# A change to a kernel

A Trainium2 kernel in Tile. Each change is traced through the code before it is run; then its result is given, and at the end why.

## The inputs

From the reference program:

~~~python
D_MODEL = 1024
BATCH = 1
SEQ = 256
DEPTH = 2
HEAD_DIM = 64
ROPE_THETA = 10000.0
RET_HEADS = 4
RET_DK = 64
RET_DV = 64
RET_CHUNK = 128
SWA_Q_HEADS = 6
SWA_KV_HEADS = 2
SWA_WINDOW = 128
SWA_BLOCK = 128
MLA_HEADS = 6
MLA_Q_RANK = 384
MLA_KV_RANK = 256
MLA_NOPE = 64
MLA_ROPE = 32
MLA_V = 64
MLA_BLOCK = 128
RET_W = RET_HEADS * RET_DV
SWA_W = SWA_Q_HEADS * HEAD_DIM
MLA_W = MLA_HEADS * MLA_V
D_MIX = RET_W + SWA_W + MLA_W
IN_SIZES = (
    RET_HEADS * RET_DK,
    RET_HEADS * RET_DK,
    RET_W,
    RET_W,
    SWA_Q_HEADS * HEAD_DIM,
    SWA_KV_HEADS * HEAD_DIM,
    SWA_KV_HEADS * HEAD_DIM,
    MLA_Q_RANK,
    MLA_KV_RANK,
    MLA_ROPE,
)
IN_COLS = sum(IN_SIZES)
N_EXPERTS = 16
N_GROUPS = 4
EXPERTS_PER_GROUP = N_EXPERTS // N_GROUPS
TOP_K = 2
D_EXPERT = 256
DEEPNORM_ALPHA = (2 * DEPTH) ** 0.25
DEEPNORM_BETA = (8 * DEPTH) ** -0.25
LN_EPS = 1e-5
RMS_EPS = 1e-6
NEG_INF = -1e30
kernel_name = "hymba_style_ret_swa_mla_grouped_moe_deepnorm"
def setup_inputs(seed: int = 0) -> dict:
    key = jax.random.key(seed)
    ks = jax.random.split(key, 20)
    f32 = jnp.float32
    nrm = lambda k, shape, s: jax.random.normal(k, shape, f32) * s
    return {
        "x": nrm(ks[0], (BATCH, SEQ, D_MODEL), 1.0),
        "w_in": nrm(ks[1], (DEPTH, D_MODEL, IN_COLS), D_MODEL ** -0.5),
        "ret_gn_w": 1.0 + nrm(ks[2], (DEPTH, RET_W), 0.02),
        "swa_sinks": nrm(ks[3], (DEPTH, SWA_Q_HEADS), 0.5),
        "mla_q_norm_w": 1.0 + nrm(ks[4], (DEPTH, MLA_Q_RANK), 0.02),
        "mla_kv_norm_w": 1.0 + nrm(ks[5], (DEPTH, MLA_KV_RANK), 0.02),
        "mla_w_uq": nrm(ks[6], (DEPTH, MLA_Q_RANK, MLA_HEADS * (MLA_NOPE + MLA_ROPE)), MLA_Q_RANK ** -0.5),
        "mla_w_ukv": nrm(ks[7], (DEPTH, MLA_KV_RANK, MLA_HEADS * (MLA_NOPE + MLA_V)), MLA_KV_RANK ** -0.5),
        "w_out": nrm(ks[8], (DEPTH, D_MIX, D_MODEL), DEEPNORM_BETA * D_MIX ** -0.5),
        "ln1_g": 1.0 + nrm(ks[9], (DEPTH, D_MODEL), 0.02),
        "ln1_b": nrm(ks[10], (DEPTH, D_MODEL), 0.02),
        "router_w": nrm(ks[11], (D_MODEL, N_EXPERTS), D_MODEL ** -0.5),
        "router_bias": nrm(ks[12], (N_EXPERTS,), 0.01),
        "exp_w_gate_up": nrm(ks[13], (DEPTH, N_EXPERTS, D_MODEL, 2 * D_EXPERT), D_MODEL ** -0.5),
        "exp_w_down": nrm(ks[14], (DEPTH, N_EXPERTS, D_EXPERT, D_MODEL), DEEPNORM_BETA * D_EXPERT ** -0.5),
        "ln2_g": 1.0 + nrm(ks[15], (DEPTH, D_MODEL), 0.02),
        "ln2_b": nrm(ks[16], (DEPTH, D_MODEL), 0.02),
    }
def setup_inputs(seed=0):
    import zlib
    import numpy as np
    out = dict(_drawn_inputs(seed))
    spreads = {}
    factors = {'ret_gn_w': 8.0, 'swa_sinks': 8.0, 'mla_q_norm_w': 6.004, 'mla_kv_norm_w': 5.941}
    for name, (base, spread) in spreads.items():
        noise = np.random.default_rng([zlib.crc32(name.encode()), seed]).standard_normal(out[name].shape)
        drawn = base * np.exp(spread * noise) if base else spread * noise
        out[name] = __import__('jax').numpy.asarray(drawn.astype(out[name].dtype))
    for name, factor in factors.items():
        out[name] = (out[name] * factor).astype(out[name].dtype)
    return out
~~~

## The kernel

This version passes the check below.

~~~python
import math
from contextlib import ExitStack
import numpy as np
import concourse.bass as bass
import concourse.tile as tile
from concourse import mybir
from concourse._compat import with_exitstack
F32 = mybir.dt.float32
F32R = mybir.dt.float32r
BF = mybir.dt.bfloat16
I32 = mybir.dt.int32
AF = mybir.ActivationFunctionType
OP = mybir.AluOpType
AX = mybir.AxisListType
DEPTH, D, S, C = 2, 1024, 256, 2336
NE, F = 16, 256
ALPHA = (2 * DEPTH) ** 0.25
LN_EPS, RMS_EPS = 1e-5, 1e-6
NEG = -1e30
CAP = 32
BIG, PICK = 1e30, 2e30
MLA_SCALE = 96.0 ** -0.5
SWA_SCALE = 0.125
K_COSR, K_SINR, K_COSM, K_SINM = 0, 128, 256, 320
K_ID, K_CAUS, K_WIN, K_DEC, K_TRI, K_SLOT, K_RANK = 384, 512, 640, 896, 1920, 2048, 2080
K_N = 2112
def constants():
    f = np.float32
    out = np.zeros((128, K_N), f)
    def trig(d, oc, os):
        inv = f(10000.0) ** (-np.arange(0, d, 2, dtype=f) / f(d))
        for t in range(2):
            ang = (np.arange(128, dtype=f) + f(128 * t))[:, None] * inv.astype(f)[None, :]
            c, s = np.cos(ang).astype(f), np.sin(ang).astype(f)
            out[:, oc + t * d:oc + (t + 1) * d] = np.concatenate([c, c], 1)
            out[:, os + t * d:os + (t + 1) * d] = np.concatenate([-s, s], 1)
    trig(64, K_COSR, K_SINR)
    trig(32, K_COSM, K_SINM)
    i = np.arange(128)
    out[:, K_ID:K_ID + 128] = np.eye(128)
    out[:, K_CAUS:K_CAUS + 128] = np.where(i[None, :] <= i[:, None], 0, NEG)
    out[:, K_WIN:K_WIN + 128] = np.where(i[None, :] > i[:, None], 0, NEG)
    out[:, K_WIN + 128:K_WIN + 256] = out[:, K_CAUS:K_CAUS + 128]
    for h in range(4):
        lg = math.log(1.0 - 2.0 ** (-5.0 - h))
        rel = (i[None, :] - i[:, None]).astype(np.float64)
        o = K_DEC + 256 * h
        out[:, o:o + 128] = np.where(rel >= 0, np.exp(np.maximum(rel, 0) * lg), 0) * 0.125
        out[:, o + 128:o + 256] = np.exp((128 + rel) * lg) * 0.125
    out[:, K_TRI:K_TRI + 128] = (i[:, None] < i[None, :])
    out[:, K_SLOT:K_SLOT + 32] = np.arange(1, 33)
    out[:, K_RANK:K_RANK + 16] = BIG
    return out
class Arena:
    def __init__(self, n):
        self.segs = [[0, n, 0]]
        self.used = {}
        self.clock = 0
    def take(self, n, top=False):
        fit = [s for s in self.segs if s[1] >= n]
        if not fit:
            return None
        if top:
            s = max(fit, key=lambda s: s[0])
        else:
            low = [s for s in fit if s[0] < LOW]
            after = [s for s in low if s[0] >= self.clock]
            s = (after or low or fit)[0]
            self.clock = s[0] + n
        if top:
            off = s[0] + s[1] - n
        else:
            off = s[0]
            s[0] += n
        s[1] -= n
        if s[1] == 0:
            self.segs.remove(s)
        self.used[off] = n
        return off
    def give(self, off):
        n = self.used.pop(off)
        self.segs.append([off, n, 0])
        self.segs.sort()
        out = []
        for s in self.segs:
            if out and out[-1][0] + out[-1][1] == s[0]:
                out[-1][1] += s[1]
            else:
                out.append(s)
        self.segs = out
class Buf:
    def __init__(self, nc, base, arena, n, name, top=False):
        self.off = arena.take(n, top)
        assert self.off is not None, (name, n, arena.segs)
        self.nc, self.base, self.arena, self.n, self.name, self.t = nc, base, arena, n, name, {}
    def whole(self, dt):
        if dt not in self.t:
            w = 2 if dt == BF else 1
            h = self.nc.alloc_sbuf_tensor_at(self.name + {F32: "", F32R: "_r", BF: "_b"}[dt], [128, self.n * w], dt,
                                             offset=self.base + 4 * self.off)
            self.t[dt] = h.ap()
        return self.t[dt]
    @property
    def ap(self):
        return self.whole(F32)
    def v(self, a=0, b=None, *dims, r=False):
        p = self.whole(F32R if r else F32)[:, a:self.n if b is None else b]
        if len(dims) == 2:
            p = p.rearrange("p (a b) -> p a b", b=dims[1])
        elif len(dims) == 3:
            p = p.rearrange("p (a b c) -> p a b c", b=dims[1], c=dims[2])
        return p
    def part(self, a, b, dt):
        if (a, b, dt) not in self.t:
            h = self.nc.alloc_sbuf_tensor_at(f"{self.name}_{a}_{b}_{dt.name}", [128, b - a], dt,
                                             offset=self.base + 4 * (self.off + a))
            self.t[a, b, dt] = h.ap()
        return self.t[a, b, dt]
    def free(self):
        self.arena.give(self.off)
def f_(ap):
    return ap.bitcast(F32)
def dram(ap, off, dims):
    return bass.AP(tensor=ap.tensor, offset=ap.offset + off, ap=[list(d) for d in dims])
ARENA = 53200
UNIT = 4096
LOW = ARENA - 10 * UNIT
@with_exitstack
def hybrid_decoder_kernel(ctx: ExitStack, tc: tile.TileContext, x, w_in, ret_gn_w, swa_sinks,
                          mla_q_norm_w, mla_kv_norm_w, mla_w_uq, mla_w_ukv, w_out, ln1_g, ln1_b,
                          router_w, router_bias, exp_w_gate_up, exp_w_down, ln2_g, ln2_b, const, out,
                          probe=None):
    nc = tc.nc
    psum = ctx.enter_context(tc.tile_pool(name="ps", bufs=1, space=bass.MemoryType.PSUM))
    base = (nc.sbuf_base + 31) // 32 * 32
    nc.alloc_sbuf_tensor("slab", [128, ARENA], F32)
    P = psum.tile([128, 8, 512], F32, name="psum")
    arena = Arena(ARENA)
    nb = [0]
    def alloc(n, name, top=None):
        if top is None:
            top = n >= 4096
        nb[0] += 1
        return Buf(nc, base, arena, n, f"{name}_{nb[0]}", top)
    act, dve, pe, gp = nc.scalar, nc.vector, nc.tensor, nc.gpsimd
    def copy(e, o, i):
        if e is act:
            act.activation(o, i, AF.Copy)
        else:
            e.tensor_copy(o, i)
    hb = [None]
    Xb = alloc(2048, "x")
    X = Xb.v(0, None, 2, 1024)
    KB = alloc(K_N, "const")
    IDB = alloc(128, "ident")
    ident = IDB.ap
    nc.sync.dma_start(ident, const[:, K_ID:K_ID + 128])
    for t in range(2):
        nc.sync.dma_start(X[:, t], dram(x, 128 * t * D, [[D, 128], [1, D]]))
    def kc(o, n):
        return KB.v(o, o + n)
    def w_src(key):
        kind, l, i = key
        if kind == "in":
            c0, n = i
            return 8 * n, [(0, 8 * n, (8, n), dram(w_in, l * D * C + c0, [[C, 128], [128 * C, 8], [1, n]]))]
        if kind == "u":
            return 3264, [(0, 1728, (3, 576), dram(mla_w_uq, l * 384 * 576, [[576, 128], [128 * 576, 3], [1, 576]])),
                          (1728, 3264, (2, 768), dram(mla_w_ukv, l * 256 * 768, [[768, 128], [128 * 768, 2], [1, 768]]))]
        if kind == "out":
            return 4096, [(0, 4096, (4, 1024), dram(w_out, (l * D + 512 * i) * D, [[D, 128], [128 * D, 4], [1, D]]))]
        if kind == "gu":
            u, h = i
            o = (l * NE + 2 * u) * D * 2 * F + 512 * h * 2 * F
            return 4096, [(0, 4096, (2, 4, 512), dram(exp_w_gate_up, o, [[512, 128], [D * 512, 2], [128 * 512, 4], [1, 512]]))]
        o = (l * NE + 2 * i) * F * D
        return 4096, [(0, 4096, (2, 2, 1024), dram(exp_w_down, o, [[D, 128], [F * D, 2], [128 * D, 2], [1, D]]))]
    B3, B4, B2, B0, B1 = (1536, 512), (2048, 288), (1024, 512), (0, 512), (512, 512)
    stream = []
    for l in range(DEPTH):
        stream += [("in", l, B3), ("in", l, B4), ("u", l, 0), ("in", l, B2), ("in", l, B0), ("in", l, B1),
                   ("out", l, 0), ("out", l, 1)]
        for u in range(8):
            stream += [("gu", l, (u, 0)), ("gu", l, (u, 1)), ("dn", l, u)]
    stream.reverse()
    W = {}
    live = [0]
    limit = [2]
    def pump(n=None):
        if n is not None:
            limit[0] = n
        while stream and live[0] < limit[0] * UNIT:
            n, parts = w_src(stream[-1])
            key = stream.pop()
            b = alloc(UNIT, "w", True)
            live[0] += b.n
            for a, z, dims, src in parts:
                o = b.v(a, z, *dims)
                if key == ("in", 0, B3):
                    for k in range(0, 8, 2):
                        nc.sync.dma_start(o[:, k:k + 2], dram(src, 128 * C * k, [src.ap[0], [src.ap[1][0], 2], src.ap[2]]))
                elif len(dims) == 3:
                    for e in range(dims[0]):
                        nc.sync.dma_start(o[:, e], bass.AP(tensor=src.tensor, offset=src.offset + e * src.ap[1][0],
                                                           ap=[src.ap[0], src.ap[2], src.ap[3]]))
                else:
                    nc.sync.dma_start(o, src)
            W[key] = b
    def wfree(key):
        b = W.pop(key)
        live[0] -= b.n
        b.free()
        pump()
    W_need = lambda key: W[key]
    pump(2)
    nc.sync.dma_start(KB.ap, const)
    small = alloc(64, "small")
    rbias = small.v(0, 16)
    mhalf = small.v(16, 32)
    dve.memset(mhalf, -0.5)
    nc.scalar.dma_start(rbias, dram(router_bias, 0, [[0, 128], [1, NE]]))
    rwb = alloc(128, "router")
    rw = rwb.v(0, None, 8, 16)
    nc.scalar.dma_start(rw, dram(router_w, 0, [[NE, 128], [128 * NE, 8], [1, NE]]))
    par = alloc(64, "par")
    rows = alloc(1024, "rows")
    nrow = alloc(128, "nrow")
    gbA = alloc(2048, "gb")
    gnb = alloc(256, "gn")
    gnr = alloc(256, "gnr")
    hstep = [0]
    def hchunk(n):
        i = hstep[0] % 4
        hstep[0] += 1
        return hb[0].v(1024 * i, 1024 * i + n, r=True)
    trb = alloc(64, "tri")
    CM = alloc(256, "caus2")
    acc_i = [0]
    mis_i = [0]
    def acc():
        acc_i[0] += 1
        return (acc_i[0] - 1) % 4
    def mis():
        mis_i[0] += 1
        return 4 + (mis_i[0] - 1) % 4
    def transpose(o, i, n=128):
        pe.transpose(o, i, ident[:n, :n] if n != 128 else ident)
    def load_rows(l):
        for i, src in enumerate((ln1_g, ln1_b, ln2_g, ln2_b)):
            nc.scalar.dma_start(rows.ap[32 * i:32 * i + 1], dram(src, l * D, [[D, 1], [1, D]]))
        nc.scalar.dma_start(gnr.ap[0:1], dram(ret_gn_w, l * 256, [[256, 1], [1, 256]]))
    def norm_rows(i):
        for j in range(2):
            gp.partition_broadcast(gbA.v(1024 * j, 1024 * j + 1024), rows.ap[64 * i + 32 * j:64 * i + 32 * j + 1])
    st = alloc(384, "stats")
    st_i = [0]
    def stat(n):
        if st_i[0] + n > 384:
            st_i[0] = 0
        o = st_i[0]
        st_i[0] += n
        return st.v(o, o + n)
    def rstd(var, eps, n, scale=1.0):
        a, b = stat(n), stat(n)
        dve.tensor_scalar(a, var, scale, eps, op0=OP.mult, op1=OP.add)
        gp.tensor_tensor(b, a, mhalf[:, 0:n], op=OP.pow)
        return b
    lnst = alloc(24, "lnst").v(0, None, 2, 12)
    def ln_stats(t, j):
        dve.bn_stats(lnst[:, t, 6 * j:6 * j + 6], X[:, t, 512 * j:512 * j + 512])
    def layer_norm(t, gb):
        mv = stat(2)
        dve.bn_aggr(mv, lnst[:, t].rearrange("p (a b) -> p a b", b=6))
        rs = rstd(mv[:, 1:2], LN_EPS, 1)
        for j in range(2):
            z = X[:, t, 512 * j:512 * j + 512]
            dve.scalar_tensor_tensor(z, z, mv[:, 0:1], gb.v(512 * j, 512 * j + 512), op0=OP.subtract, op1=OP.mult)
            dve.scalar_tensor_tensor(z, z, rs, gb.v(1024 + 512 * j, 1536 + 512 * j), op0=OP.mult, op1=OP.add)
    def split_T(src_of, t, n_k, H, L, scale=None):
        tt = slice(128 * t, 128 * t + 128)
        for k0 in range(0, n_k, 4):
            m = min(4, n_k - k0)
            b = mis()
            for a in range(m):
                transpose(P[:, b, a * 128:a * 128 + 128], src_of(k0 + a))
            if scale is None:
                pv = P[:, b, :128 * m].rearrange("p (a b) -> p a b", b=128)
                act.activation(H[:, k0:k0 + m, tt], pv, AF.Copy)
                dve.tensor_sub(L[:, k0:k0 + m, tt], pv, f_(H[:, k0:k0 + m, tt]))
            else:
                for a in range(m):
                    pv = P[:, b, 128 * a:128 * a + 128]
                    sc = scale[:, k0 + a:k0 + a + 1]
                    act.activation(H[:, k0 + a, tt], pv, AF.Copy, scale=sc)
                    dve.scalar_tensor_tensor(L[:, k0 + a, tt], pv, sc, f_(H[:, k0 + a, tt]), op0=OP.mult, op1=OP.subtract)
    def split_w(b, o, n, h=None):
        h = hchunk(n) if h is None else h
        w, wl = b.v(o, o + n), b.part(o, o + n, F32R)
        act.activation(h, w, AF.Copy)
        dve.tensor_sub(wl, w, f_(h))
        return h, wl
    def mm3(o, xh, xl, wh, wl, first, last):
        pe.matmul(o, xh, wh, start=first, stop=False)
        pe.matmul(o, xh, wl, start=False, stop=False)
        pe.matmul(o, xl, wh, start=False, stop=last)
    def rope(o, i, cos, sin, nh, d):
        h = d // 2
        t2 = alloc(nh * d, "rope")
        tv = t2.v(0, None, nh, d)
        cb = cos[:, None, :].to_broadcast([128, nh, d])
        for s in range(2):
            dve.tensor_mul(tv[:, :, s * h:s * h + h], i[:, :, h - s * h:d - s * h],
                           sin[:, None, s * h:s * h + h].to_broadcast([128, nh, h]))
        dve.tensor_mul(o, i, cb)
        gp.tensor_tensor(o, o, tv, op=OP.add)
        t2.free()
    def mixers(l):
        hb[0] = alloc(4096, "h")
        XHL = alloc(4096, "xT")
        XH, XL = XHL.v(0, 2048, 8, 256, r=True), XHL.v(2048, 4096, 8, 256, r=True)
        for t in range(2):
            split_T(lambda k: X[:, t, 128 * k:128 * k + 128], t, 8, XH, XL)
        pump(5)
        gq, gkv, sink = par.v(0, 3), par.v(3, 5), par.v(8, 14)
        nc.scalar.dma_start(nrow.ap[0:3], dram(mla_q_norm_w, l * 384, [[128, 3], [1, 128]]))
        nc.scalar.dma_start(nrow.ap[3:5], dram(mla_kv_norm_w, l * 256, [[128, 2], [1, 128]]))
        b = mis()
        transpose(P[:, b, 0:5], nrow.ap[0:5], 5)
        copy(act, par.v(0, 5), P[:, b, 0:5])
        nc.scalar.dma_start(sink, dram(swa_sinks, l * 6, [[0, 128], [1, 6]]))
        sink8 = par.v(16, 22)
        gp.tensor_scalar(sink8, sink, 1.0 / SWA_SCALE, 1.0, op0=OP.mult, op1=OP.mult)
        load_rows(l)
        gp.partition_broadcast(gnb.ap, gnr.ap[0:1])
        norm_rows(0)
        def project(blk, evac):
            n = blk[1]
            b = W[("in", l, blk)]
            banks = [acc(), acc()]
            for k0 in range(0, 8, 2):
                h, lo = split_w(b, k0 * n, 2 * n)
                for k in (k0, k0 + 1):
                    wh, wl = (y[:, (k - k0) * n:(k - k0 + 1) * n] for y in (h, lo))
                    for t in range(2):
                        mm3(P[:, banks[t], :n], XH[:, k, 128 * t:128 * t + 128], XL[:, k, 128 * t:128 * t + 128],
                            wh, wl, k == 0, k == 7)
            for t in range(2):
                evac(t, P[:, banks[t], :n])
            wfree(("in", l, blk))
        def rms(t, p, n, dst):
            junk = alloc(n, "junk")
            ss = stat(1)
            act.activation(junk.ap, p, AF.Square, accum_out=ss)
            rs = rstd(ss, RMS_EPS, 1, 1.0 / n)
            act.activation(dst, p, AF.Copy, scale=rs)
            junk.free()
        SV = alloc(256, "sv")
        sv = SV.v(0, None, 2, 128)
        CQ = alloc(768, "cq")
        cq = CQ.v(0, None, 2, 384)
        CKV = alloc(512, "ckv")
        ckv = CKV.v(0, None, 2, 256)
        KPE = alloc(64, "kpe")
        kpe = KPE.v(0, None, 2, 32)
        def ev3(t, p):
            copy(dve, sv[:, t], p[:, 0:128])
            rms(t, p[:, 128:512], 384, cq[:, t])
        def ev4(t, p):
            rms(t, p[:, 0:256], 256, ckv[:, t])
            rope(kpe[:, t:t + 1], p[:, 256:288][:, None, :], kc(K_COSM + 32 * t, 32), kc(K_SINM + 32 * t, 32), 1, 32)
        project(B3, ev3)
        project(B4, ev4)
        CT = alloc(2560, "cT")
        cqH, cqL = CT.v(0, 768, 3, 256, r=True), CT.v(768, 1536, 3, 256, r=True)
        ckH, ckL = CT.v(1536, 2048, 2, 256, r=True), CT.v(2048, 2560, 2, 256, r=True)
        for t in range(2):
            split_T(lambda k: cq[:, t, 128 * k:128 * k + 128], t, 3, cqH, cqL, gq)
            split_T(lambda k: ckv[:, t, 128 * k:128 * k + 128], t, 2, ckH, ckL, gkv)
        CQ.free()
        CKV.free()
        SQK = alloc(1024, "sqk")
        sqk = SQK.v(0, None, 2, 512)
        project(B2, lambda t, p: copy(act if t else dve, sqk[:, t], p))
        wu = W[("u", l, 0)]
        Q = alloc(1152, "mq")
        q = Q.ap.rearrange("p (t h d) -> p t h d", t=2, h=6)
        K = alloc(1152, "mk")
        k_ = K.ap.rearrange("p (t h d) -> p t h d", t=2, h=6)
        V = alloc(768, "mv")
        v = V.ap.rearrange("p (t h d) -> p t h d", t=2, h=6)
        uqs = [split_w(wu, 576 * i, 576) for i in range(3)]
        for t in range(2):
            for hf in range(2):
                b = mis()
                for i in range(3):
                    mm3(P[:, b, :288], cqH[:, i, 128 * t:128 * t + 128], cqL[:, i, 128 * t:128 * t + 128],
                        uqs[i][0][:, 288 * hf:288 * hf + 288], uqs[i][1][:, 288 * hf:288 * hf + 288], i == 0, i == 2)
                pv = P[:, b, :288].rearrange("p (h d) -> p h d", d=96)
                act.activation(q[:, t, 3 * hf:3 * hf + 3, 0:64], pv[:, :, 0:64], AF.Copy)
                rope(q[:, t, 3 * hf:3 * hf + 3, 64:96], pv[:, :, 64:96], kc(K_COSM + 32 * t, 32),
                     kc(K_SINM + 32 * t, 32), 3, 32)
        uks = [split_w(wu, 1728 + 768 * i, 768) for i in range(2)]
        for t in range(2):
            for hf in range(2):
                b = mis()
                for i in range(2):
                    mm3(P[:, b, :384], ckH[:, i, 128 * t:128 * t + 128], ckL[:, i, 128 * t:128 * t + 128],
                        uks[i][0][:, 384 * hf:384 * hf + 384], uks[i][1][:, 384 * hf:384 * hf + 384], i == 0, i == 1)
                pv = P[:, b, :384].rearrange("p (h d) -> p h d", d=128)
                act.activation(k_[:, t, 3 * hf:3 * hf + 3, 0:64], pv[:, :, 0:64], AF.Copy)
                dve.tensor_copy(v[:, t, 3 * hf:3 * hf + 3, :], pv[:, :, 64:128])
            gp.tensor_copy(k_[:, t, :, 64:96], kpe[:, t][:, None, :].to_broadcast([128, 6, 32]))
        CT.free()
        wfree(("u", l, 0))
        KPE.free()
        QT = alloc(1536, "qT")
        qT = QT.v(0, None, 6, 256)
        KT = alloc(1536, "kT")
        kT = KT.v(0, None, 6, 256)
        for h0 in range(0, 6, 2):
            for src, dst, e in ((q, qT, act), (k_, kT, dve)):
                b = mis()
                for a in range(2):
                    for t in range(2):
                        transpose(P[:96, b, (2 * a + t) * 128:(2 * a + t + 1) * 128], src[:, t, h0 + a])
                copy(e, dst[:96, h0:h0 + 2], P[:96, b].rearrange("p (a b) -> p a b", b=256))
        Q.free()
        K.free()
        MIX = alloc(4096, "mixT")
        mH, mL = MIX.v(0, 2048, 8, 256, r=True), MIX.v(2048, 4096, 8, 256, r=True)
        def attend(kcix, s0, s1, banks, mask1, scale, vof, snk=None):
            sb = [alloc(384, "p0"), alloc(384, "p1")]
            pts = [alloc(384, "pt0"), alloc(384, "pt1")]
            mx, nb, sm, rc, es = (stat(4) for _ in range(5))
            part = ((0, 128), (128, 384))
            for u in range(2):
                init = -3.0e38 if snk is None else sink8[:, snk + u:snk + u + 1]
                for t, (a, z) in enumerate(part):
                    c = 2 * u + t
                    dve.tensor_tensor_reduce(out=sb[u].v(a, z), in0=(s0, s1)[t][u],
                                             in1=mask1 if t else kc(K_CAUS, 128), scale=1.0, scalar=init,
                                             op0=OP.add, op1=OP.max, accum_out=mx[:, c:c + 1])
                dve.tensor_scalar(nb[:, 2 * u:2 * u + 2], mx[:, 2 * u:2 * u + 2], -scale, None, op0=OP.mult)
                for t, (a, z) in enumerate(part):
                    c = 2 * u + t
                    act.activation(sb[u].v(a, z), sb[u].v(a, z), AF.Exp, bias=nb[:, c:c + 1], scale=scale,
                                   accum_out=sm[:, c:c + 1])
            if snk is not None:
                dve.tensor_tensor(es.rearrange("p (u t) -> p u t", t=2), nb.rearrange("p (u t) -> p u t", t=2),
                                  sink[:, snk:snk + 2][:, :, None].to_broadcast([128, 2, 2]), op=OP.add)
                act.activation(es, es, AF.Exp)
                dve.tensor_add(sm, sm, es)
            dve.reciprocal(rc, sm)
            for u in range(2):
                for t, (a, z) in enumerate(part):
                    dve.tensor_scalar(sb[u].v(a, z), sb[u].v(a, z), rc[:, 2 * u + t:2 * u + t + 1], None, op0=OP.mult)
                for i in range(3):
                    transpose(P[:, banks[u], 128 * i:128 * i + 128], sb[u].v(128 * i, 128 * i + 128))
                copy(act if u else dve, pts[u].ap, P[:, banks[u], :384])
            b = banks[0]
            for u in range(2):
                pe.matmul(P[64 * u:64 * u + 64, b, 0:256], vof(u, 0), pts[u].v(0, 256), start=True, stop=False,
                          skip_group_check=True)
            for u in range(2):
                pe.matmul(P[64 * u:64 * u + 64, b, 128:256], vof(u, 1), pts[u].v(256, 384), start=False, stop=True,
                          skip_group_check=True)
            act.activation(mH[:, kcix], P[:, b, 0:256], AF.Copy)
            dve.tensor_sub(mL[:, kcix], P[:, b, 0:256], f_(mH[:, kcix]))
            for x_ in sb + pts:
                x_.free()
        def latent(pr):
            banks = [mis(), mis()]
            for u in range(2):
                h, b = 2 * pr + u, banks[u]
                pe.matmul(P[:, b, 0:128], qT[:96, h, 0:128], kT[:96, h, 0:128], start=True, stop=True)
                pe.matmul(P[:, b, 128:384], qT[:96, h, 128:256], kT[:96, h, :], start=True, stop=True)
            attend(5 + pr, [P[:, b, 0:128] for b in banks], [P[:, b, 128:384] for b in banks], banks, CM.ap, MLA_SCALE,
                   lambda u, t: v[:, t, 2 * pr + u, :])
        def window(pr):
            banks = [mis(), mis()]
            kvs = [(2 * pr + u) // 3 for u in range(2)]
            for t in range(2):
                n = 128 * (t + 1)
                kk = kvv[:, 2 * kvs[0]:2 * kvs[0] + 2, 0:n] if kvs[0] == kvs[1] else kvv[:, 0:4:3, 0:n]
                pe.matmul(P[:, banks[t], 0:2 * n], sqT[:, pr, 128 * t:128 * t + 128], kk, start=True, stop=True)
            attend(2 + pr, [P[:, banks[0], 128 * u:128 * u + 128] for u in range(2)],
                   [P[:, banks[1], 256 * u:256 * u + 256] for u in range(2)], banks, kc(K_WIN, 256), SWA_SCALE,
                   lambda u, t: sv[:, t, 64 * kvs[u]:64 * kvs[u] + 64], 2 * pr)
        for pr in range(3):
            latent(pr)
        V.free()
        QT.free()
        KT.free()
        pump(6)
        RQK = alloc(1024, "rqk")
        rqk = RQK.v(0, None, 2, 512)
        def ev0(t, p):
            rope(rqk[:, t].rearrange("p (h d) -> p h d", d=64), p.rearrange("p (h d) -> p h d", d=64),
                 kc(K_COSR + 64 * t, 64), kc(K_SINR + 64 * t, 64), 8, 64)
        project(B0, ev0)
        SQT = alloc(768, "sqT")
        sqT = SQT.v(0, None, 3, 256)
        b = mis()
        for a in range(2):
            for t in range(2):
                transpose(P[:, b, (2 * a + t) * 128:(2 * a + t + 1) * 128], sqk[:, t, 128 * a:128 * a + 128])
        copy(act, sqT[:, 0:2], P[:, b].rearrange("p (a b) -> p a b", b=256))
        b = mis()
        for a in range(2):
            for t in range(2):
                transpose(P[:, b, (2 * a + t) * 128:(2 * a + t + 1) * 128], sqk[:, t, 256 + 128 * a:384 + 128 * a])
        copy(dve, sqT[:, 2], P[:, b, 0:256])
        kvar = alloc(1024, "kvar")
        gp.memset(kvar.ap, 0.0)
        kvv = kvar.v(0, None, 4, 256)
        for kv in range(2):
            for u in range(2):
                copy(act if u else dve, kvv[64 * u:64 * u + 64, 2 * kv + u], P[64 * kv:64 * kv + 64, b, 256:512])
        SQK.free()
        for pr in range(3):
            window(pr)
        kvar.free()
        SV.free()
        SQT.free()
        RV = alloc(512, "rv")
        rv = RV.v(0, None, 2, 256)
        RG = alloc(512, "rg")
        rg = RG.v(0, None, 2, 256)
        def ev1(t, p):
            copy(act, rv[:, t], p[:, 0:256])
            th = alloc(256, "tanh")
            act.activation(th.ap, p[:, 256:512], AF.Tanh, scale=0.5)
            dve.scalar_tensor_tensor(th.ap, th.ap, 1.0, p[:, 256:512], op0=OP.add, op1=OP.mult)
            dve.scalar_tensor_tensor(rg[:, t], th.ap, 0.5, gnb.ap, op0=OP.mult, op1=OP.mult)
            th.free()
        project(B1, ev1)
        XHL.free()
        RKT = alloc(512, "rkT")
        rkT = RKT.v(0, None, 2, 256)
        qvar = alloc(1024, "qvar")
        gp.memset(qvar.ap, 0.0)
        qvv = qvar.v(0, None, 2, 512)
        for pr in range(2):
            b = mis()
            for a, c0 in ((0, 128 * pr), (1, 256 + 128 * pr)):
                for t in range(2):
                    transpose(P[:, b, (2 * a + t) * 128:(2 * a + t + 1) * 128], rqk[:, t, c0:c0 + 128])
            copy(act, rkT[:, pr], P[:, b, 256:512])
            for u in range(2):
                copy(dve if u else act, qvv[64 * u:64 * u + 64, pr, 256 * u:256 * u + 256], P[64 * u:64 * u + 64, b, 0:256])
        RQK.free()
        RO = alloc(512, "ro")
        ro = RO.v(0, None, 2, 256)
        ATs = []
        for pr in range(2):
            AT = alloc(768, "AT")
            ATs.append(AT)
            b0, b1 = mis(), mis()
            pe.matmul(P[:, b0, :], rkT[:, pr, 0:128], qvv[:, pr], start=True, stop=True)
            pe.matmul(P[:, b1, 0:256], rkT[:, pr, 128:256],
                      qvv[:, pr].rearrange("p (u i) -> p u i", u=2)[:, :, 128:256], start=True, stop=True)
            dve.tensor_mul(AT.v(0, 512), P[:, b0, :], kc(K_DEC + 512 * pr, 512))
            dve.tensor_mul(AT.v(512, 768, 2, 128), P[:, b1, 0:256].rearrange("p (u i) -> p u i", u=2),
                           kc(K_DEC + 512 * pr, 512).rearrange("p (u i) -> p u i", u=2)[:, :, 0:128])
        for t in range(2):
            b = mis()
            for h in range(4):
                at0, at1 = ATs[h // 2].v(0, 512), ATs[h // 2].v(512, 768, 2, 128)
                u = h % 2
                o = P[:, b, 64 * h:64 * h + 64]
                pe.matmul(o, at0[:, 256 * u + 128 * t:256 * u + 128 * t + 128], rv[:, 0, 64 * h:64 * h + 64],
                          start=True, stop=t == 0)
                if t:
                    pe.matmul(o, at1[:, u], rv[:, 1, 64 * h:64 * h + 64], start=False, stop=True)
            mv = stat(8).rearrange("p (u a) -> p u a", a=2)
            for h in range(4):
                bs = stat(6)
                dve.bn_stats(bs, P[:, b, 64 * h:64 * h + 64])
                dve.bn_aggr(mv[:, h], bs)
            rs = rstd(mv[:, :, 1], LN_EPS, 4)
            o3, g3 = (y.rearrange("p (h d) -> p h d", d=64) for y in (ro[:, t], rg[:, t]))
            dve.tensor_tensor(o3, P[:, b, 0:256].rearrange("p (h d) -> p h d", d=64),
                              mv[:, :, 0:1].to_broadcast([128, 4, 64]), op=OP.subtract)
            gp.tensor_tensor(g3, g3, rs[:, :, None].to_broadcast([128, 4, 64]), op=OP.mult)
            dve.tensor_mul(ro[:, t], ro[:, t], rg[:, t])
            b = mis()
            for pr in range(2):
                transpose(P[:, b, 128 * pr:128 * pr + 128], ro[:, t, 128 * pr:128 * pr + 128])
            pv = P[:, b, 0:256].rearrange("p (a b) -> p a b", b=128)
            act.activation(mH[:, 0:2, 128 * t:128 * t + 128], pv, AF.Copy)
            dve.tensor_sub(mL[:, 0:2, 128 * t:128 * t + 128], pv, f_(mH[:, 0:2, 128 * t:128 * t + 128]))
        for x_ in ATs + [RV, RG, RKT, RO, qvar]:
            x_.free()
        R = Routing(l)
        order = (5, 6, 7, 2, 3, 4, 0, 1)
        for j in range(2):
            hs = {}
            for k in order:
                h = hb[0].v(512 * k, 512 * k + 512, r=True)
                hs[k] = split_w(W[("out", l, k // 4)], 1024 * (k % 4) + 512 * j, 512, h)
            for t in range(2):
                bk = 2 * t + j
                for k in order:
                    mm3(P[:, bk, :], mH[:, k, 128 * t:128 * t + 128], mL[:, k, 128 * t:128 * t + 128],
                        hs[k][0], hs[k][1], k == order[0], k == order[-1])
                z = X[:, t, 512 * j:512 * j + 512]
                dve.scalar_tensor_tensor(z, z, ALPHA, P[:, bk, :], op0=OP.mult, op1=OP.add)
                ln_stats(t, j)
                if j:
                    layer_norm(t, gbA)
                    R.route(t)
        pump(0)
        hb[0].free()
        wfree(("out", l, 0))
        wfree(("out", l, 1))
        MIX.free()
        return R
    def mask_init():
        gp.memset(CM.v(0, 128), 0.0)
        gp.tensor_copy(CM.v(128, 256), kc(K_CAUS, 128))
    mask_init()
    class Routing:
        def __init__(self, l):
            self.l = l
            arena.clock = 0
            self.SX = alloc(80, "route2")
            self.GT = alloc(1024, "gt")
            self.gt = self.GT.v(0, None, 2, 512, r=True)
            self.X1T = alloc(2048, "x1T")
            self.x1T = self.X1T.v(0, None, 8, 256)
            self.OHb = alloc(1024, "oh")
            self.oh = self.OHb.v(0, None, 2, 512, r=True)
            self.OHG = alloc(1024, "ohg")
            self.ohg = self.OHG.v(0, None, 2, 512)
            self.SM = alloc(640, "route")
            self.gex = self.SX.v(0, 32, 2, 16)
            self.qs = self.SX.v(32, 64)
            self.gs = self.SX.v(64, 72, 2, 4)
            self.gsp = self.SX.v(72, 80)
        def route(self, t):
            x1T, oh, ohg, gt = self.x1T, self.oh, self.ohg, self.gt
            tt = slice(128 * t, 128 * t + 128)
            m = self.SM.v(320 * t, 320 * t + 320)
            for g in range(2):
                b = mis()
                for a in range(4):
                    transpose(P[:, b, 128 * a:128 * a + 128], X[:, t, 128 * (4 * g + a):128 * (4 * g + a) + 128])
                copy(act if g else dve, x1T[:, 4 * g:4 * g + 4, tt], P[:, b].rearrange("p (a b) -> p a b", b=128))
            b = mis()
            for k in range(8):
                pe.matmul(P[:16, b, 0:128], rw[:, k], x1T[:, k, tt], start=k == 0, stop=k == 7)
            lt = m[:16, 0:128]
            copy(act, lt, P[:16, b, 0:128])
            b = mis()
            transpose(P[:, b, 0:16], lt, 16)
            sc, bi = m[:, 128:144], m[:, 144:160]
            act.activation(sc, P[:, b, 0:16], AF.Sigmoid)
            dve.tensor_add(bi, sc, rbias)
            b4 = bi.rearrange("p (g a) -> p g a", a=4)
            rev = bass.AP(tensor=b4.tensor, offset=b4.offset + 3, ap=[list(b4.ap[0]), [4, 4], [-1, 2]])
            pr6 = m[:, 160:184].rearrange("p (g a) -> p g a", a=6)
            dve.tensor_add(pr6[:, :, 0:2], b4[:, :, 0:2], b4[:, :, 2:4])
            dve.tensor_add(pr6[:, :, 2:4], b4[:, :, 0:4:2], b4[:, :, 1:4:2])
            dve.tensor_add(pr6[:, :, 4:6], b4[:, :, 0:2], rev)
            gv, mb = m[:, 184:196], m[:, 196:220]
            gp.tensor_copy(gv[:, 4:12], kc(K_RANK, 8))
            gp.tensor_copy(mb[:, 16:24], kc(K_RANK, 8))
            dve.tensor_reduce(gv[:, 0:4], pr6, axis=AX.X, op=OP.max)
            t8 = m[:, 220:228]
            dve.max(t8, gv[:, 0:11])
            dve.match_replace(gv[:, 0:11], t8, gv[:, 0:11], PICK)
            dve.tensor_scalar(gv[:, 0:4], gv[:, 0:4], PICK, -BIG, op0=OP.is_lt, op1=OP.mult)
            dve.tensor_tensor(mb[:, 0:16].rearrange("p (g a) -> p g a", a=4), b4,
                              gv[:, 0:4][:, :, None].to_broadcast([128, 4, 4]), op=OP.add)
            u8 = m[:, 228:236]
            dve.max(u8, mb[:, 0:22])
            dve.match_replace(mb[:, 0:22], u8, mb[:, 0:22], PICK)
            mk = self.SM.whole(BF)[:, 2 * (320 * t + 240):2 * (320 * t + 240) + 16]
            dve.tensor_scalar(mk, mb[:, 0:16], PICK, None, op0=OP.is_equal)
            b = mis()
            pe.matmul(P[:, b, 0:16], trib, mk, start=True, stop=True)
            q = self.qs[:, 16 * t:16 * t + 16]
            dve.scalar_tensor_tensor(q, P[:, b, 0:16], 1.0, mk, op0=OP.add, op1=OP.mult)
            dve.tensor_tensor(oh[:, t].rearrange("p (e s) -> p e s", s=CAP),
                              q[:, :, None].to_broadcast([128, 16, CAP]),
                              kc(K_SLOT, CAP)[:, None, :].to_broadcast([128, 16, CAP]), op=OP.is_equal)
            ssum = stat(1)
            gate = m[:, 256:272]
            dve.scalar_tensor_tensor(gate, sc, 1.0, mk, op0=OP.mult, op1=OP.mult, accum_out=ssum)
            dve.reciprocal(ssum, ssum)
            dve.tensor_scalar(gate, gate, ssum, None, op0=OP.mult)
            dve.scalar_tensor_tensor(self.gex[:, t], q, float(CAP), gate, op0=OP.is_gt, op1=OP.mult)
            gp.tensor_tensor(ohg[:, t].rearrange("p (e s) -> p e s", s=CAP),
                             f_(oh[:, t]).rearrange("p (e s) -> p e s", s=CAP),
                             gate[:, :, None].to_broadcast([128, 16, CAP]), op=OP.mult)
        def gather(self, t):
            act.activation(self.x1[0][:, t], X[:, t], AF.Copy)
            dve.tensor_sub(self.x1[1][:, t], X[:, t], f_(self.x1[0][:, t]))
            gp.tensor_scalar(X[:, t], X[:, t], ALPHA, 1.0, op0=OP.mult, op1=OP.mult)
            for k in range(8):
                b = every()
                for i in range(2):
                    pe.matmul(P[:, b, :], self.x1[i][:, t, 128 * k:128 * k + 128], self.oh[:, t], start=i == 0, stop=i == 1)
                copy(act if k % 2 else dve, self.xg[k // 4][:, k % 4, :, t, :], P[:, b].rearrange("p (e s) -> p e s", s=CAP))
    ev_i = [0]
    def every():
        ev_i[0] += 1
        return (ev_i[0] - 1) % 8
    def experts(R):
        l = R.l
        norm_rows(1)
        R.XHL = alloc(4096, "x1HL")
        R.x1 = [R.XHL.v(0, 2048, 2, 1024, r=True), R.XHL.v(2048, 4096, 2, 1024, r=True)]
        XG = [alloc(4096, "xg0"), alloc(4096, "xg1")]
        R.xg = [y.ap.rearrange("p (k e t s) -> p k e t s", k=4, e=16, t=2) for y in XG]
        xg, gt, ohg = R.xg, R.gt, R.ohg
        pump(6)
        qm, qmx = stat(1), stat(1)
        dve.tensor_reduce(qm, R.qs, axis=AX.X, op=OP.max)
        b = every()
        transpose(P[0:1, b, 0:128], qm)
        dve.tensor_reduce(qmx[0:1], P[0:1, b, 0:128], axis=AX.X, op=OP.max)
        qi = stat(1).bitcast(I32)
        dve.tensor_copy(qi[0:1], qmx[0:1])
        for t in range(2):
            R.gather(t)
        for t in range(2):
            b = every()
            for g in range(4):
                transpose(P[:, b, 128 * g:128 * g + 128], ohg[:, t, 128 * g:128 * g + 128])
            dve.tensor_reduce(R.gs[:, t], P[:, b].rearrange("p (g i) -> p g i", i=128), axis=AX.X, op=OP.add)
            dve.tensor_scalar(gt[:, t], P[:, b], 0.0, None, op0=OP.is_gt)
        for par_ in range(2):
            for ei in range(2):
                for t in range(2):
                    qd, so = 64 * ei + 32 * t, 32 * (2 * par_ + ei)
                    act.activation(R.gsp[qd:qd + 32, par_:8:2], R.gs[so:so + 32, t], AF.Copy, scale=0.5)
        R.XHL.free()
        R.SM.free()
        R.OHb.free()
        R.OHG.free()
        ovf = nc.values_load(qi[0:1, 0:1])
        with tc.If(ovf > CAP):
            overflow(l, R.x1T, R.gex)
        R.X1T.free()
        pump(7)
        for u in range(8):
            g, pb = u // 2, u % 2
            bk = 4 + u % 2
            for hf in range(2):
                w = W[("gu", l, (u, hf))].v(0, None, 2, 4, 512)
                for k in range(4):
                    for e in range(2):
                        pe.matmul(P[64 * e:64 * e + 64, bk, :], xg[hf][:, k, 2 * u + e].rearrange("p t s -> p (t s)"),
                                  w[:, e, k], start=hf == 0 and k == 0, stop=hf == 1 and k == 3, skip_group_check=True)
                wfree(("gu", l, (u, hf)))
            TH = alloc(256, "th")
            dst = alloc(256, "a")
            act.activation(TH.ap, P[:, bk, 0:256], AF.Tanh, scale=0.5)
            dve.scalar_tensor_tensor(TH.ap, TH.ap, 1.0, P[:, bk, 0:256], op0=OP.add, op1=OP.mult)
            dve.scalar_tensor_tensor(dst.ap, TH.ap, R.gsp[:, u:u + 1], P[:, bk, 256:512], op0=OP.mult, op1=OP.mult)
            TH.free()
            for f in range(2):
                transpose(P[:, bk, 128 * f:128 * f + 128], dst.v(128 * f, 128 * f + 128))
            dst.free()
            AT = alloc(256, "aT")
            copy(act, AT.ap, P[:, bk, 0:256])
            w = W[("dn", l, u)].v(0, None, 2, 2, 1024)
            if pb == 0:
                YE = alloc(4096, "ye")
                yH, yL = YE.v(0, 2048, 2, 1024, r=True), YE.v(2048, 4096, 2, 1024, r=True)
            for j in range(2):
                for f in range(2):
                    for e in range(2):
                        pe.matmul(P[64 * e:64 * e + 64, 6 + j, :], AT.v(128 * f + 64 * e, 128 * f + 64 * e + 64),
                                  w[:, e, f, 512 * j:512 * j + 512], start=f == 0, stop=f == 1, skip_group_check=True)
                for t in range(2):
                    for ei in range(2):
                        so, qd = 64 * ei + 32 * t, 32 * (2 * pb + ei)
                        pv = P[so:so + 32, 6 + j, :]
                        jj = slice(512 * j, 512 * j + 512)
                        act.activation(yH[qd:qd + 32, t, jj], pv, AF.Copy)
                        dve.tensor_sub(yL[qd:qd + 32, t, jj], pv, f_(yH[qd:qd + 32, t, jj]))
            wfree(("dn", l, u))
            AT.free()
            if pb == 1:
                for t in range(2):
                    for j in range(2):
                        for i, y in enumerate((yH, yL)):
                            pe.matmul(P[:, 2 * t + j, :], gt[:, t, 128 * g:128 * g + 128],
                                      y[:, t, 512 * j:512 * j + 512], start=g == 0 and i == 0,
                                      stop=g == 3 and i == 1, skip_group_check=True)
                YE.free()
        for t in range(2):
            for j in range(2):
                z = X[:, t, 512 * j:512 * j + 512]
                dve.tensor_add(z, z, P[:, 2 * t + j, :])
                ln_stats(t, j)
            layer_norm(t, gbA)
        for bf in (R.GT, R.SX, *XG):
            bf.free()
        acc_i[0] = 0
    def overflow(l, x1T, gex):
        wt = [alloc(512, "ow0"), alloc(512, "ow1")]
        wd = alloc(1024, "owd")
        th, a_, at = alloc(256, "oth"), alloc(256, "oa"), alloc(256, "oat")
        for e in range(NE):
            for t in range(2):
                for k in range(8):
                    w = wt[k % 2].ap
                    nc.sync.dma_start(w, dram(exp_w_gate_up, ((l * NE + e) * D + 128 * k) * 512, [[512, 128], [1, 512]]))
                    pe.matmul(P[:, 4, :], x1T[:, k, 128 * t:128 * t + 128], w, start=k == 0, stop=k == 7)
                act.activation(th.ap, P[:, 4, 0:256], AF.Tanh, scale=0.5)
                dve.scalar_tensor_tensor(th.ap, th.ap, 1.0, P[:, 4, 0:256], op0=OP.add, op1=OP.mult)
                dve.scalar_tensor_tensor(a_.ap, th.ap, 0.5, P[:, 4, 256:512], op0=OP.mult, op1=OP.mult)
                dve.tensor_scalar(a_.ap, a_.ap, gex[:, t, e:e + 1], None, op0=OP.mult)
                for f in range(2):
                    transpose(P[:, 5, 128 * f:128 * f + 128], a_.v(128 * f, 128 * f + 128))
                copy(act, at.ap, P[:, 5, 0:256])
                for f in range(2):
                    nc.sync.dma_start(wd.ap, dram(exp_w_down, ((l * NE + e) * F + 128 * f) * D, [[D, 128], [1, D]]))
                    for j in range(2):
                        pe.matmul(P[:, 6 + j, :], at.v(128 * f, 128 * f + 128), wd.v(512 * j, 512 * j + 512),
                                  start=f == 0, stop=f == 1)
                for j in range(2):
                    z = X[:, t, 512 * j:512 * j + 512]
                    dve.tensor_add(z, z, P[:, 6 + j, :])
        for b in wt + [wd, th, a_, at]:
            b.free()
    trib = trb.whole(BF)
    dve.tensor_copy(trib, kc(K_TRI, 128))
    for l in range(DEPTH):
        R = mixers(l)
        if probe is not None and probe(tc, nc, l, "mix", X, out):
            return
        experts(R)
        if probe is not None and probe(tc, nc, l, "moe", X, out):
            return
    for t in range(2):
        nc.sync.dma_start(dram(out, 128 * t * D, [[D, 128], [1, D]]), X[:, t])
_INS = ["x", "w_in", "ret_gn_w", "swa_sinks", "mla_q_norm_w", "mla_kv_norm_w", "mla_w_uq", "mla_w_ukv", "w_out",
        "ln1_g", "ln1_b", "router_w", "router_bias", "exp_w_gate_up", "exp_w_down", "ln2_g", "ln2_b"]
def kernel(**inputs):
    import concourse.bacc as _bacc
    from concourse.bass_utils import run_bass_kernel_spmd as _run
    nc = _bacc.Bacc("TRN2", target_bir_lowering=False, num_devices=1)
    arrays, args = {}, []
    for name in _INS:
        a = np.ascontiguousarray(inputs[name])
        arrays[f"in_{name}_dram"] = a
        args.append(nc.dram_tensor(f"in_{name}_dram", a.shape, mybir.dt.from_np(a.dtype), kind="ExternalInput").ap())
    arrays["in_const_dram"] = constants()
    args.append(nc.dram_tensor("in_const_dram", (128, K_N), F32, kind="ExternalInput").ap())
    o = nc.dram_tensor("out_0_dram", (1, S, D), F32, kind="ExternalOutput").ap()
    with tile.TileContext(nc) as tc:
        hybrid_decoder_kernel(tc, *args, o)
    r = _run(nc, [arrays], core_ids=[0])
    return r.results[0]["out_0_dram"]
~~~

## The check

Each version is built for the chip and then run in the instruction-level simulator with its race detector on. The run must end, and the outputs must be finite and agree with the reference within bounds. A version can fail by a data race, a semaphore race, a deadlock, NaN or inf, wrong values, a read of memory that it has not written, or a refusal by the build. The simulator fills memory that was never written with NaN and refuses most reads of bytes that still belong to an earlier tile. Tile gives a tile its slot at its first write; tiles of one tag take their slots in the order in which the code first writes them, while other ready work may be reordered; a deadlock over slots is found when the kernel is built.

## Change 1, to the kernel above

~~~diff
--- before.py
+++ after.py
@@ -295,7 +295,7 @@
                     dve.scalar_tensor_tensor(L[:, k0 + a, tt], pv, sc, f_(H[:, k0 + a, tt]), op0=OP.mult, op1=OP.subtract)
     def split_w(b, o, n, h=None):
         h = hchunk(n) if h is None else h
-        w, wl = b.v(o, o + n), b.part(o, o + n, F32R)
+        w, wl = b.part(o, o + n, F32), b.part(o, o + n, F32R)
         act.activation(h, w, AF.Copy)
         dve.tensor_sub(wl, w, f_(h))
         return h, wl
~~~

### Trace

1. One hunk, in `split_w`. The float32 source `w` changes from `b.v(o, o + n)`, a slice of the whole-buffer tensor, to `b.part(o, o + n, F32)`, a separate tensor over the same words. `wl`, `h`, PSUM banks, loops and arena space are untouched. Callers: `project` (buffers `"in"`), `uqs` and `uks` (buffer `"u"`), the output projection (buffers `"out"`).

2. Same bytes? `v` takes columns a..b of a tensor at `offset=self.base + 4 * self.off`. `part` places its tensor at `self.base + 4 * (self.off + a)` with shape `[128, b - a]`. Column 0 of the part is word `off + a`, which is column a of the whole tensor.
 - B3, n=512: `split_w(b, k0 * n, 2 * n)` gives words 0..1024, 1024..2048, 2048..3072, 3072..4096.
 - B4, n=288: 0..576, 576..1152, last 1728..2304.
 - `uqs`: 0..576, 576..1152, 1152..1728. `uks`: 1728..2496, 2496..3264.
 - `"out"`, j=0, k=5: 1024..1536. j=1, k=7: 3584..4096. j=1, k=1: 1536..2048.
 Every range lies inside `UNIT` = 4096 and is the address range that `wl` already has.

3. Name or cache clash? The cache key is `(a, b, dt)` and the name ends in `dt.name`, so the float32 and float32r parts are distinct tensors. `b.name` carries the counter `nb[0]`, so names differ per buffer. `whole(dt)` caches under `dt` alone, a different key.

4. Legal operand? `w` is a float32 SBUF tensor of 128 partitions at a multiple of 4 bytes. ScalarE reads it in `act.activation(h, w, AF.Copy)` and VectorE in `dve.tensor_sub(wl, w, f_(h))`. The Trainium skill, "SBUF — State Buffer", asks that an operand start at a multiple of its element size, which holds. Shape `[128, n]` equals the old slice, and both inputs of the subtraction start at partition 0.

5. Who writes these bytes under the new name before the first read? Nobody. `pump` writes `o = b.v(a, z, *dims)` with `nc.sync.dma_start(o, src)`, under the whole-buffer name. For B3 of layer 0 these are four DMAs `o[:, k:k + 2]`, one per 1024-word chunk. The activation now reads a tensor such as `w_N_0_1024_float32` that no instruction writes. The question is whether the wait on the DMA survives. If ordering went by tensor name, the activation would carry no wait and would race the load or read unwritten memory. The dependency tracker is not printed, so the printed kernel is searched for places where correctness hangs on ordering across names.

6. Cross-name read after write in the printed lines:
 - `dve.tensor_copy(trib, ...)` stays within one name and tells nothing.
 - `pump` reuses space: `wfree` returns a 4096-word block and the next `alloc(UNIT, "w", True)` gets it under a new name. The DMA into it has no explicit wait on the matmuls that read the old `wl` there. Only address-based tracking can order that pair.
 - `alloc(n, "junk")`, `"rope"`, `"p0"`, `"AT"` take freed arena words under new names, written by different engines, again without an explicit edge.
 - `hb[0]` (float32r) is freed and its words go to DMA-filled or engine-written buffers.
 Of these pairs, at least `pump`'s DMA into a freed weight block is a certain race under name-only tracking, and the version passes the race detector. The pairs of this step are write-after-read and write-after-write cases, but they need the same overlap test that would give the new read its wait on the DMA.

7. Could the read be refused as bytes belonging to another tensor? The check speaks of bytes that still belong to an earlier tile. The last writer of words 0..1024 is the DMA under the whole-buffer name, while the reader is the part. Is there a printed read under a name other than the last writer's? `oh` is written as float32r and read through `f_(oh[:, t])`, a bitcast of the same tensor. `mk` is written and read as `whole(BF)`. `wl` is written and read as the float32r part. `gp.memset(qvar.ap)` and `qvv` share one tensor. In the old `split_w`, chunk 0's `wl` write changes the owner of words 0..1024 only, and later reads of `w` touch other words. Every read found uses its writer's name, and the reason for `f_` being a bitcast is consistent with that. The new read is the first to break this, with no line closing it.

8. In-place subtraction: `tensor_sub(wl, w, ...)` overlaps exactly, element for element, as before. It must follow the activation, and its read of `h` gives that order. Values would be unchanged if the bytes were delivered.

9. Weighing. Addresses, shapes and legality close. Step 6 makes a lost wait unlikely, so a race ranks second. Step 7 stays open: the first `act.activation(h, w, AF.Copy)` in `project(B3, ev3)` of layer 0 reads a tensor never written under its name, on every schedule. A pass is possible if ownership goes by address only. The forecast is a refused read of bytes held by another tensor.

Verdict before the run: it reads memory that it has not written, or goes out of bounds (chance of passing: 30 in 100).

### Result

The version read memory that it had not written, or went out of bounds.

~~~text
RuntimeError: Attempt to read data for sbuf tensor w_4_0_1024_float32_141 (id: 32) accessed memory that's potentially conflicting with
  - w_4_64 (line 99, id: 9)
~~~

## Trying a fix

Step 7 found it. The reader `w_4_0_1024_float32_141` (id 32) is the new part of words 0 to 1024; `w_4_64` (id 9, line 99) is the whole-buffer tensor that `pump` fills. Every `"in"`, `"u"` and `"out"` load needs matching part destinations.

~~~diff
--- before.py
+++ after.py
@@ -196,14 +196,17 @@
             live[0] += b.n
             for a, z, dims, src in parts:
-                o = b.v(a, z, *dims)
-                if key == ("in", 0, B3):
-                    for k in range(0, 8, 2):
-                        nc.sync.dma_start(o[:, k:k + 2], dram(src, 128 * C * k, [src.ap[0], [src.ap[1][0], 2], src.ap[2]]))
-                elif len(dims) == 3:
+                if len(dims) == 3:
+                    o = b.v(a, z, *dims)
                     for e in range(dims[0]):
                         nc.sync.dma_start(o[:, e], bass.AP(tensor=src.tensor, offset=src.offset + e * src.ap[1][0],
                                                            ap=[src.ap[0], src.ap[2], src.ap[3]]))
                 else:
-                    nc.sync.dma_start(o, src)
+                    row, step = dims[1], src.ap[1][0]
+                    g = {"in": 2 * row, "u": row, "out": 512}[key[0]]
+                    m = min(g, row)
+                    for c in range(0, z - a, g):
+                        o = b.part(a + c, a + c + g, F32).rearrange("p (a b) -> p a b", b=m)
+                        nc.sync.dma_start(o, dram(src, c // row * step + c % row,
+                                                  [src.ap[0], [step, g // m], [1, m]]))
             W[key] = b
     def wfree(key):
~~~

Each load now writes the same cached part that `split_w` reads: four per `"in"` buffer, five for `"u"`, eight per `"out"`. The pieces cover the same words, and source offsets follow row and column. `"gu"` and `"dn"` keep their whole-buffer destinations. More DMAs and tensor names bring a small risk in the build or in semaphore ordering; arena space is unchanged. A pass is likely. Chance of passing: 88 in 100.

The patched version passed the check.

The run confirms that the refused read is gone once loads and reads share parts; the patched version was not run on a chip. The patch removes the refused mismatch of tensors and keeps the change of `split_w` whole. The loads still put the same values in the same words, so the runs do not show whether change 1 would have gone wrong on a chip without the patch. It gives up the single DMA for a whole `"out"` block, for each part of `"u"`, and for an `"in"` block other than layer 0's B3. The printed code shows no other place to mend.

## Why change 1 failed

The rule comes from the message and the check: most reads, this one among them, are refused where the bytes belong to another tensor, even at identical addresses. Before the change, `w` was a slice of the same whole-buffer tensor that the DMA wrote. On a chip the values would be correct if the read waits on the DMA; that wait depends on an unprinted tracker.

The trace in hindsight. Steps 5 and 7 decided the case, and both hold on this point. Step 6 rested on the unprinted dependency tracker: it inferred ordering across names from arena reuse. The result settles the doubt of step 9: ownership goes by tensor, not by address only. The race that step 9 ranked second was not reported, and in the patched version the load and the read share a tensor.

To carry over. When a read moves to another tensor placed over the same SBUF bytes with `alloc_sbuf_tensor_at`, find the instruction that last wrote those bytes and check that it wrote them through that same tensor. Where a cache hands out such tensors, for most reads the writer and the reader must get the same tensor from it at every caller, here by the same range and dtype; either may then use a slice or a bitcast of that tensor.
